# A change to a kernel

A Trainium2 kernel in raw Bass. Each change is traced through the code before it is run; then its result is given, and at the end why.

## The inputs

From the reference program:

~~~python
D_MODEL = 1024
BATCH = 1
SEQ = 1024
DEPTH = 1
D_MIX = 2 * D_MODEL
D_CONV = D_MIX // 2
D_LRU = D_MIX - D_CONV
CONV_GROUPS = 8
LRU_HEADS = 8
LRU_HEAD_DIM = D_LRU // LRU_HEADS
CONV_KERNEL = 31
SHORT_CONV = 4
LRU_C = 8.0
D_IN = 3 * D_CONV + 2 * D_LRU
EPS = 1e-6
GRID_W = 64
CTX_LEN = 256
N_MIXERS = 2
M_HEADS = 4
M_DV = D_MODEL // M_HEADS
M_DK = M_DV // 2
M_CHUNK = 128
M_PROJ = 2 * M_HEADS * M_DK + 2 * M_HEADS * M_DV + 4 * M_HEADS
F_GROUPS = 8
F_GROUP_DIM = D_MODEL // F_GROUPS
FFN_DIM = 2816
CONV_W = 3
_drawn_inputs = setup_inputs
def setup_inputs(seed=0):
    out = dict(first_inputs(seed))
    for name, value in second_inputs(seed + 1).items():
        if name != "x":
            out[name + "_2"] = value
    return out
def setup_inputs(seed=0):
    import zlib
    import numpy as np
    out = dict(_drawn_inputs(seed))
    spreads = {}
    factors = {'dw_b': 3.961,
     'cln_b': 6.651,
     'pw2_b': 3.675,
     'br': 8.0,
     'bi': 5.924,
     'ffn_conv_b_2': 7.823}
    for name, (base, spread) in spreads.items():
        noise = np.random.default_rng([zlib.crc32(name.encode()), seed]).standard_normal(out[name].shape)
        drawn = base * np.exp(spread * noise) if base else spread * noise
        out[name] = __import__('jax').numpy.asarray(drawn.astype(out[name].dtype))
    for name, factor in factors.items():
        out[name] = (out[name] * factor).astype(out[name].dtype)
    return out
~~~

## The kernel

This version passes the check below. Parts that the changes do not touch are left out, as marked.

~~~python
from contextlib import ExitStack
import concourse.bass as bass
from concourse import mybir
F32 = mybir.dt.float32
F32R = mybir.dt.float32r
ALU = mybir.AluOpType
ACT = mybir.ActivationFunctionType
ds = bass.ds
P = 128
EPS = 1e-6
BIG = 1e30
GRID = 64
def block_pair_kernel(nc, A, out):
    x, ctx = A["x"][0], A["ctx_2"][0]
    SEQ, D = x.shape
    CTX = ctx.shape[0]
    KD = D // P
    NT = SEQ // P
    NC = CTX // P
    TAPS = A["dw_w"].shape[1]
    SHORT = A["sc_w"].shape[1]
    FFN = A["ffn_down_w_2"].shape[1]
    KF = FFN // P
    HEADS, DK, DV = 4, P, D // 4
    ALL = CTX + SEQ
    NCH = ALL // P
    HQ = HEADS * DK
    MP = A["m_in_w_2"].shape[2]
    GATE_ROW = MP - 4 * HEADS
    LRU_C = 8.0
    LOG1P_TERMS = 9
    VW = DV + 1
    mod_w, w_in, pw2_w, w_out = A["mod_w"][0], A["w_in"][0], A["pw2_w"][0], A["w_out"][0]
    ada_w, m_in_w, m_out_w = A["ada_w_2"][0], A["m_in_w_2"][0], A["m_out_w_2"][0]
    up_w, down_w = A["ffn_up_w_2"][0], A["ffn_down_w_2"][0]
    def dram(name, shape):
        return nc.dram_tensor(name, shape, F32).ap()
    xT_d = dram("xT_d", [D, SEQ])
    ctxT_d = dram("ctxT_d", [D, CTX])
    lru_d = dram("lru_d", [D, SEQ])
    cs_d = dram("cs_d", [D, SEQ])
    x2_d = dram("x2_d", [D, SEQ])
    proj_d = dram("proj_d", [MP, ALL])
# ... lines 44 to 73 left out
    with ExitStack() as ctxs:
# ... lines 75 to 80 left out
        def share(total, *events):
            at_count = 0
# ... lines 83 to 91 stand in the diff
                        ("m2", "q2_ok", KD), ("mult_ok", "d_ok", KD), ("lx_sb", "s_ps", KD), ("ls_sb", "den_ps", KD), ("a_ok", "num_ps", KD),
                        ("rms0", "gate_ok", NT // 2 + 1), ("rms1", "hs_ok", NT // 2 + 1)):
            share(f"{a}_then_{b}", (a, n), (b, 0))
        share("pool_stage", ("msum_zero", 1), ("pads_zero", 2), ("xssq_zero", 1))
        def ev(name):
            name = shared.get(name, (name, 0))[0]
            if name not in sems:
                sems[name] = sem(name)
            return sems[name]
# ... lines 101 to 104 left out
        def at(name, n):
            return ev(name), n + (1 if name in BEGIN_AT_ONE else shared.get(name, (name, 0))[1])
        XH = sb("XH", [P, KD, SEQ], F32R)
        XL = sb("XL", [P, KD, SEQ], F32R)
        XCH = sb("XCH", [P, KD, CTX], F32R)
        XCL = sb("XCL", [P, KD, CTX], F32R)
        raw = [sb(f"raw{s}", [P, KD, P]) for s in range(2)]
        wh = [sb(f"wh{s}", [P, KD, P], F32R) for s in range(2)]
        wl = [sb(f"wl{s}", [P, KD, P], F32R) for s in range(2)]
        B1 = sb("B1", [P, KD, SEQ])
        B2 = sb("B2", [P, KD, SEQ])
        VP = SEQ + 32
        LP = SEQ + 4
        SCR = sb("SCR", [P, VP + LP + 5 * SEQ])
# ... lines 119 to 124 left out
        CA = sb("CA", [P, KD, 4])
        MOD = sb("MOD", [P, 3 * KD])
        ADA = sb("ADA", [P, 6 * KD, 2])
        SC = sb("SC", [P, 9, KD])
# ... lines 129 to 136 left out
        PS = [ctxs.enter_context(nc.psum_tensor(f"PS{b}", [P, SEQ], F32)) for b in range(4)]
        vpad = SCR[:, 0:VP]
        lxpad = SCR[:, VP:VP + LP]
        T = [SCR[:, 0:SEQ], SCR[:, VP:VP + SEQ]] + [SCR[:, VP + LP + SEQ * n:VP + LP + SEQ * (n + 1)] for n in range(5)]
        LS = T[0][:, 0:5 * 2 * HEADS * ALL // P].rearrange("p (q w) -> p q w", q=5)
        b2 = B2[:].rearrange("p k t -> p (k t)")
        b1 = B1[:].rearrange("p k t -> p (k t)")
        ls_t, sg_t, vc_t, th_t, cs_t = (b2[:, n * D:(n + 1) * D] for n in range(3, 8))
# ... lines 145 to 150 stand in the diff
            return PV[:, ds(k + col[name], 1)]
# ... lines 152 to 158 stand in the diff
            m = {}
# ... lines 160 to 176 left out
        NCOL = 3 * 2 * HEADS
        COLS = b1[:, end:end + NCH * NCOL].rearrange("p (c n) -> p c n", n=NCOL)
        ECOL = b2[:, end:end + NCH * 4 * HEADS].rearrange("p (c n) -> p c n", n=4 * HEADS)
        ROWS = b2[0:NCOL, n_loaded + HQ:n_loaded + HQ + ALL]
# ... lines 181 to 184 left out
        landed = [sem("landed0"), sem("landed1")]
        hi_done, lo_done, unit_used = sem("hi_done"), sem("lo_done"), sem("unit_used")
        taken = [sem("psum_taken0"), sem("psum_taken1")]
        gates_in = ev("gate_weights_landed")
        class Product:
            unit, tile = 0, 0
            def __init__(self, n, units=None, tiles=None):
                self.U, self.T, self.n = Product.unit, Product.tile, n
                Product.unit += units or n
                Product.tile += tiles or n
                self.end = Product.unit + 2
# ... lines 196 to 203 stand in the diff
        G7 = [Product(KD) for _ in down]
        LAST_UNIT = Product.unit
        def cols_of(w, k0, kc, c):
            return w[k0 * P:(k0 + kc) * P, :].rearrange("(k p) n -> p k n", p=P)[:, :, ds(c, P)]
# ... lines 208 to 210 left out
            def loop(self, i, n):
                self.base, self.i, self.n, self.k = self.base + self.k, i, n, 0
            def done(self, times):
                assert self.k == self.n, (self.k, self.n)
                self.base, self.i, self.n, self.k = self.base + self.n * times, 0, 0, 0
# ... lines 216 to 220 left out
            def link(self, ins):
                self.sig(ins)
                self.wait()
        def bc(a, n):
            return a.rearrange("p (h o) -> p h o", o=1).to_broadcast([a.shape[0], a.shape[1], n])
        def recurrence(eng, prepare, heads, step=None, steps=0):
            def pair(k, at4, seq, seq_next, more=True):
                nxt = at4 + 1
                if more:
                    prepare(k + nxt // 4, nxt % 4 // 2, nxt % 2, seq_next)
                heads(k, at4 // 2, at4 % 2, seq)
# ... lines 232 to 249 left out
        def _(sp):
            def unit(U, slot, src, kc=KD, counted=False):
                sp.wait_ge(lo_done, U + 1)
                if counted:
                    sp.sem_inc(ev("sp_passed"), 1)
                sp.dma_start(raw[slot][:, 0:kc, :], src).then_inc(landed[slot], 16)
# ... lines 256 to 330 left out
            with sp.Fori(0, KD // 2) as i:
                for s in range(2):
# ... lines 333 to 393 stand in the diff
                    row = (2 * q + d) * HEADS if q < 3 else NCOL + (2 * d + q - 3) * HEADS
# ... lines 395 to 401 stand in the diff
                if not isinstance(n, int) or n >= 2:
# ... lines 403 to 432 left out
            with sp.Fori(0, NT // 2 - 1) as i:
                for s in range(2):
                    sp.wait_ge(*at("hs_ok", 2 * i + s + 1))
# ... lines 436 to 446 stand in the diff
                    sp.wait_ge(*at("x3_sb", k - 1))
                sp.dma_start(T[k % 2], x2_d[k * P:(k + 1) * P, :]).then_inc(ev(f"x2_in{k % 2}"), 16)
            def act_store(j):
# ... lines 450 to 460 stand in the diff
            for g, (k0, kc) in enumerate(down):
                for k in range(kc):
                    if n >= 2:
                        sp.wait_ge(*at("xl_G7", n - 1))
                    sp.dma_start(T[4 + n % 2], act_d[(k0 + k) * P:(k0 + k + 1) * P, :]).then_inc(ev(f"act_in{n % 2}"), 16)
# ... lines 466 to 475 stand in the diff
                    sp.dma_start(out[0][ds(2 * P * i + s * P, P), :], T[2 + s]).then_inc(ev(f"fin_out{s}"), 16)
# ... lines 477 to 479 left out
        def _(pool):
# ... lines 481 to 536 left out
            def low_tiles(g, n=None):
                n = n or g.n
                if n >= 2:
                    with pool.Fori(0, n // 2) as i:
                        for s in range(2):
                            low(g.U + 1 + 2 * i + s, (g.U + 1 + s) % 2)
                if n % 2:
                    low(g.U + n, (g.U + n) % 2)
# ... lines 545 to 554 left out
            with pool.Fori(0, KD // 2) as i:
                for s in range(2):
                    low(G3.U + 1 + 2 * i + s, (G3.U + 1 + s) % 2)
                    pool.wait_ge(*at("sq_ok", 2 * i + s + 1))
# ... lines 559 to 566 stand in the diff
                m = M[d]["slots"][slot]
                pool.wait_ge(*at("w_ok", 2 * j + (2 * NC + d + 1)))
# ... lines 569 to 603 left out
        def _(act):
            step = Chain(act, "act_step")
            f = nc.scalar.activation
            def high(U, slot, kc=KD):
                act.wait_ge(landed[slot], U // 2 * 16 + 16)
                act.wait_ge(unit_used, U + 1)
                f(wh[slot][:, 0:kc, :], raw[slot][:, 0:kc, :], ACT.Copy).then_inc(hi_done, 1)
            def high_at(base, i, kc=KD):
# ... lines 612 to 631 stand in the diff
# ... lines 632 to 712 left out
            with act.Fori(0, KD) as j:
# ... lines 714 to 719 stand in the diff
                    act.wait_ge(unit_used, L1.end)
                f(XH[:, k, :], T[2 + k % 2], ACT.Copy).then_inc(ev("xh_G1"), 1)
            act.wait_ge(*at("vpad_ok", KD))
# ... lines 723 to 729 stand in the diff
# ... lines 730 to 734 left out
                step.link(f(T[2 + k % 2], B1[:, k, :], ACT.Silu, scale=pcol("cln_g", k), bias=pcol("cln_b", k)))
                if k == 0:
# ... lines 737 to 788 stand in the diff
# ... lines 789 to 821 left out
            def read_high(c, s, load=True):
# ... lines 823 to 825 left out
                f(XH[:, :, ds(P * c, P)], T[2 + s].rearrange("p (k t) -> p k t", k=KD), ACT.Copy).then_inc(ev("xh_r"), 1)
            for d in range(2):
# ... lines 828 to 833 stand in the diff
                step.loop(i, 2)
# ... lines 835 to 837 left out
# ... lines 838 to 846 stand in the diff
                    f(B1[:, ds(t, 1), :].rearrange("p a t -> p (a t)"), PS[b][:], ACT.Copy).then_inc(ev("y_sb"), 1)
                    act.wait_ge(*at("yssq_ok", t + 1))
                    f(T[3], PS[b][:], ACT.Square).then_inc(ev("ysq_ok"), 1)
# ... lines 850 to 855 stand in the diff
# ... lines 856 to 864 left out
            for k in range(KD):
                act.wait_ge(*at("h2_t", k + 1))
# ... lines 867 to 874 stand in the diff
                act.wait_ge(*at("ffn_silu", j))
                f(T[0], PS[b][:], ACT.Copy).then_inc(ev("g_sb"), 1)
                f(T[1], PS[b][:], ACT.Identity, scale=pcol("ffn_conv_w", j + KF), bias=pcol("ffn_conv_b_2", j)).then_inc(ev("g_sb"), 1)
                act.wait_ge(*at("g_sb", 2 * j + 2))
                act.sem_inc(taken[b], 1)
                high_at(G6.U + 2, j)
# ... lines 881 to 888 stand in the diff
                        act.wait_ge(unit_used, (G6 if g == 0 else G7[g - 1]).end)
# ... lines 890 to 899 stand in the diff
                        f(T[3], B1[:, t, :], ACT.Square).then_inc(ev("zsq_ok"), 1)
# ... lines 901 to 908 left out
        def _(pe):
            mm = nc.tensor.matmul
            def product(ps, w, kc, X, n, first=0):
                XHt, XLt = X
                step_n = min(n, 512)
                total, seen = 3 * kc, 0
                for k in range(kc):
                    for W, Y in ((wh[w], XHt), (wl[w], XHt), (wh[w], XLt)):
                        for c in range(0, n, step_n):
                            last = mm(ps[:, c:c + step_n], W[:, k, :], Y[:, k, c:c + step_n], start=(seen == 0), stop=(seen == total - 1))
                        seen += 1
                return last
            def tile(U, slot, ps, tk, nth, kc=KD, X=(XH, XL), n=SEQ):
# ... lines 922 to 935 stand in the diff
                last.then_inc(ev(event), 1)
            pe.sem_inc(unit_used, 2)
# ... lines 938 to 980 left out
            with pe.Fori(0, KD) as j:
# ... lines 982 to 1001 left out
                product(PS[2], 1, KD, (XH, XL), SEQ).then_inc(unit_used, 1)
# ... lines 1003 to 1030 stand in the diff
            pe.wait_ge(taken[1], G5.T // 2 + 1)
            pe.wait_ge(*at("gate_rows_in", 16))
            for c in range(NCH):
                last = nc.tensor.transpose(PS[1][:, NCOL * c:NCOL * (c + 1)], ROWS[:, P * c:P * (c + 1)], ident[0:NCOL, 0:NCOL])
# ... lines 1035 to 1083 left out
            with pe.Fori(0, NT // 2) as i:
                for s in range(2):
                    c = 2 * i + s
                    pe.wait_ge(*at("hn_ok", c + 1))
                    pe.wait_ge(*at(f"yT_free{s}", i))
                    for k in range(KD):
# ... lines 1090 to 1105 stand in the diff
            pe.wait_ge(*at("fin_ok", KD))
            for t in range(NT):
                if t >= 2:
                    pe.wait_ge(*at("fin_sb", t - 1))
                for k in range(KD):
                    last = nc.tensor.transpose(PS[t % 2][:, k * P:(k + 1) * P], B1[:, k, t * P:(t + 1) * P], ident[:])
                last.then_inc(ev("out_ps"), 1)
        @block.vector
        def _(dve):
# ... lines 1115 to 1129 left out
            V.tensor_copy(PV[:], PS[2][:, 0:NST * P]).then_inc(ev("pv"), 1)
# ... lines 1131 to 1161 left out
            dve.sem_inc(ev("pj"), 1)
# ... lines 1163 to 1167 left out
            dve.sem_inc(ev("mod_ok"), 1)
# ... lines 1169 to 1227 left out
            step.link(V.tensor_tensor(SC[:, 5, :], SC[:, 5, :], pvec("final_g", KD), ALU.mult))
# ... lines 1229 to 1231 left out
            dve.sem_inc(ev("sc_ok"), 1)
# ... lines 1233 to 1242 left out
            dve.sem_inc(ev("var_ok"), 1)
# ... lines 1244 to 1247 left out
                V.tensor_tensor(XL[:, k, :], T[2 + k % 2], XH[:, k, :].bitcast(F32), ALU.subtract).then_inc(ev("xl_G2"), 1)
# ... lines 1249 to 1253 left out
            def tiles(g, evac, n=None):
                with dve.Fori(0, g.n // 2) as i:
                    if n:
                        step.loop(i, 2 * n)
                    for s in range(2):
                        b = (g.T + s) % 2
                        dve.wait_ge(unit_used, 2 * i + (g.U + s + 3))
                        evac(2 * i + s, s, i, PS[b], taken[b])
                if n:
                    step.done(g.n // 2)
# ... lines 1264 to 1274 left out
                V.tensor_tensor(XL[:, k, :], B1[:, k, :], XH[:, k, :].bitcast(F32), ALU.subtract).then_inc(ev("xl_G3"), 1)
            def g3(t, s, i, ps, tk):
                row = B2[:, ds(t, 1), :].rearrange("p a t -> p (a t)")
                step.link(V.tensor_tensor(T[2], ps[:], row, ALU.add))
                dve.sem_inc(tk, 1)
                dve.wait_ge(*at(f"res_in{s}", 16 * i + 16))
# ... lines 1281 to 1314 stand in the diff
            stt(out=LS[:, 0, :], in0=LS[:, 0, :], scalar=0.0, in1=LS[:, 4, :], op0=ALU.min, op1=ALU.subtract).then_inc(ev("lf_sb"), 1)
# ... lines 1316 to 1321 stand in the diff
            reverse(RI, UN[0])
            reverse(RF, UN[1])
# ... lines 1324 to 1335 left out
            for q in range(5):
                reverse(UN[q], RQ[q])
# ... lines 1338 to 1344 stand in the diff
                step.link(V.memset(M[d]["C"], 0.0))
                step.link(V.memset(M[d]["va"][:, :, DV:VW], 1.0))
            dve.sem_inc(ev("rec_zero"), 1)
# ... lines 1348 to 1351 left out
            DEN = PS[0][:, SEQ - HEADS:SEQ]
# ... lines 1353 to 1362 left out
                V.tensor_tensor(w["kw"], PS[0][:, 0:HQ].rearrange("p (h n) -> p h n", h=HEADS), bc(col(ECOL, 1, n, d), P), ALU.mult).then_inc(ev("kw_ok"), 1)
# ... lines 1364 to 1367 left out
            def heads(k, slot, d, seq):
# ... lines 1369 to 1378 left out
                for h in range(HEADS):
                    dve.wait_ge(*at("dc_ps", HEADS * x + (h + 1)))
                    C = M[d]["C"][:, h, :]
# ... lines 1382 to 1436 left out
            dve.sem_inc(ev("n2_done"), 1)
# ... lines 1438 to 1473 left out
                    V.tensor_tensor(XL[:, k, :], T[4 + n % 2], XH[:, k, :].bitcast(F32), ALU.subtract).then_inc(ev("xl_G7"), 1)
# ... lines 1475 to 1507 left out
~~~

## The check

Each version is built for the chip and then run in the instruction-level simulator with its race detector on. The run must end, and the outputs must be finite and agree with the reference within bounds. A version can fail by a data race, a semaphore race, a deadlock, NaN or inf, wrong values, a read of memory that it has not written, or a refusal by the build. The simulator fills memory that was never written with NaN and refuses most reads of bytes that still belong to an earlier tile.

## Change 1, to the kernel above

~~~diff
--- before.py
+++ after.py
@@ -83,9 +83,9 @@
             for name, n in events:
                 shared[name] = (total, at_count)
                 at_count += n
-        share("x_high", ("xh_L1", KD), ("xh_G1", KD), ("xh_G2", KD), ("xh_G3", KD), ("xh_c", KD), ("xh_r", NT), ("xh_G6", KD), ("xh_G7", KF))
+        share("x_high", ("xh_L1", KD), ("xh_G1", KD), ("xh_G2", KD), ("xh_G3", KD), ("xh_c", KD), ("xh_Gx", KD), ("xh_r", NT), ("xh_G6", KD), ("xh_G7", KF))
         share("x_low", ("xl_L1", KD), ("xl_G1", KD), ("xl_G2", KD), ("xl_G3", KD), ("xl_c", KD), ("xl_Gx", KD), ("xl_r", NT), ("xl_G6", KD), ("xl_G7", KF))
-        share("dve_stage", *((n, 1) for n in ("stage_zero", "pv", "pj", "mod_ok", "sc_ok", "var_ok", "n1_ms", "x1_used", "lf_sb", "rows_sb", "rec_zero", "n2_done")))
+        share("dve_stage", *((n, 1) for n in ("stage_zero", "pv", "pj", "mod_ok", "sc_ok", "var_ok", "n1_ms", "lf_sb", "rows_sb", "rec_zero", "n2_done")))
         share("pe_stage", *((n, 1) for n in ("stage_ps", "mean_ps", "var_ps", "stat1_ps", "stat1_ps2", "stat2_ps", "stat3_ps", "stat4_ps")))
         share("act_stage", *((n, 1) for n in ("lam_e", "ln_sd", "n1_sd1", "n1_sd2", "f_e", "n2_sd", "n3_sd", "n4_sd")))
         for a, b, n in (("xsh", "w_ok", KD), ("xsl", "va_ok", KD), ("i_ok", "kw_ok", KD), ("r_ok", "t_ps", KD), ("th_ok", "e_ok", KD),
@@ -145,6 +145,7 @@
         ada_t = b2[:, 0:3 * D].rearrange("p (k n) -> p k n", k=KD)
         xsH = XCH[:].rearrange("p k t -> p (k t)")[:, 0:SEQ]
         xsL = XCL[:].rearrange("p k t -> p (k t)")[:, 0:SEQ]
+        cn = B1[:, 4:6, :].rearrange("p a (b t) -> p (a b) t", t=CTX)
         xs_t, r_t, i_t, a_t, msum_t = T[2:7]
         HN = T[4:6]
         def pcol(name, k=0):
@@ -152,7 +153,8 @@
         def pvec(name, n):
             return PV[:, col[name]:col[name] + n]
         RF, RI, RB, RM, RZ, RO = (b2[0:36, ALL * n:ALL * (n + 1)] for n in range(6))
-        UN = [b1[0:36, 2 * D + ALL * n:2 * D + ALL * (n + 1)] for n in range(4)] + [RB]
+        UN = [b1[0:36, ALL * n:ALL * (n + 1)] for n in range(2, 6)] + [RB]
+        stage = [b1[:, ALL * n:ALL * (n + 1)] for n in range(2)]
         RQ = [RI, RF, RO, RZ, RM]
         M = []
         for d, flat in enumerate((b1, b2)):
@@ -196,8 +198,10 @@
         L1 = Product(KD, 6 * KD, 4 * KD)
         G1a, G1b = Product(KD // 2), Product(KD // 2)
         G2, G3 = Product(KD), Product(KD)
-        GcG, Gc = Product(1), Product(3 * HQ // P)
         GxG, Gx = Product(1), Product(GATE_ROW // P)
+        Q_TILES, KV_TILES = HQ // P, (HQ + D) // P
+        PAIR = GxG.T % 2
+        STORES = [(1 + Gx.n - n + 1) // 2 for n in range(2)]
         G5 = Product(KD)
         G6 = Product(2 * KF)
         down = [(k, min(KD, KF - k)) for k in range(0, KF, KD)]
@@ -333,61 +337,67 @@
                     unit(G2.U + 2 * i + s, s, cols_of(pw2_w, 0, KD, 2 * P * i + s * P))
                     cs_load(2 * i + s, s, i)
             for s in range(2):
+                unit(G3.U + s, s, cols_of(w_out, 0, KD, s * P))
+            sp.wait_ge(*at("ctxT_out", 16 * NC))
+            sp.wait_ge(*at("xl_G3", KD))
+            sp.dma_start(cn, ctxT_d.rearrange("(k p) t -> p k t", p=P)).then_inc(ev("ctx_in"), 16)
+            for s in range(2):
                 sp.wait_ge(*at(f"cs_free{s}", KD // 2))
                 sp.wait_ge(*at(f"xT_out{s}", 16 * NT // 2))
-            with sp.Fori(0, KD // 2) as i:
-                for s in range(2):
-                    unit(G3.U + 2 * i + s, s, cols_of(w_out, 0, KD, 2 * P * i + s * P))
-                    sp.wait_ge(*at(f"res_free{s}", i))
-                    sp.dma_start(T[s], xT_d[ds(2 * P * i + s * P, P), :]).then_inc(ev(f"res_in{s}"), 16)
-            sp.wait_ge(*at("ctxT_out", 16 * NC))
-            sp.wait_ge(unit_used, G3.end)
-            sp.dma_start(B1[:, 2:4, :].rearrange("p a (b t) -> p (a b) t", t=CTX),
-                         ctxT_d.rearrange("(k p) t -> p k t", p=P)).then_inc(ev("ctx_in"), 16)
-            def proj_store(n, s, row, c0, c1):
-                sp.wait_ge(*at("proj_sb", n + 1))
-                sp.dma_start(proj_d[ds(row, P), c0:c1], B1[:, s, 0:c1 - c0]).then_inc(ev(f"proj_out{s}"), 16)
-            unit(GcG.U, 0, cols_of(m_in_w, 0, KD, MP - P))
-            unit(Gc.U, 1, cols_of(m_in_w, 0, KD, HQ))
-            sp.wait_ge(*at("proj_sb", 1))
-            sp.dma_start(proj_d[GATE_ROW:MP, 0:CTX], B1[P - 4 * HEADS:P, 0, 0:CTX]).then_inc(ev("proj_out0"), 16)
-            with sp.Fori(0, Gc.n // 2 - 1) as i:
-                for s in range(2):
-                    unit(Gc.U + 1 + 2 * i + s, s, cols_of(m_in_w, 0, KD, HQ + 2 * P * i + (1 + s) * P))
-                    proj_store(2 * i + s + 1, 1 - s, 2 * P * i + HQ + s * P, 0, CTX)
-            unit(Gc.U + Gc.n - 1, 0, cols_of(m_in_w, 0, KD, HQ + (Gc.n - 1) * P))
-            proj_store(Gc.n - 1, 1, HQ + (Gc.n - 2) * P, 0, CTX)
-            unit(GxG.U, 1, cols_of(m_in_w, 0, KD, MP - P))
-            proj_store(Gc.n, 0, HQ + (Gc.n - 1) * P, 0, CTX)
-            for k in range(KD):
-                sp.wait_ge(*at("x2_sb", k + 1))
-                sp.dma_start(x2_d[k * P:(k + 1) * P, :], T[2 + k % 2]).then_inc(ev(f"x2_out{k % 2}"), 16)
-            unit(Gx.U, 0, cols_of(m_in_w, 0, KD, 0))
-            sp.wait_ge(*at("proj_sb", Gc.n + 2))
-            sp.dma_start(proj_d[GATE_ROW:MP, CTX:ALL], B1[P - 4 * HEADS:P, 1, :]).then_inc(ev("proj_out1"), 16)
+                sp.dma_start(T[s], xT_d[s * P:(s + 1) * P, :]).then_inc(ev(f"res_in{s}"), 16)
+            with sp.Fori(0, KD // 2 - 1) as i:
+                for s in range(2):
+                    unit(G3.U + 2 + 2 * i + s, s, cols_of(w_out, 0, KD, 2 * P * i + (2 + s) * P))
+                    sp.wait_ge(*at(f"res_free{s}", i + 1))
+                    sp.dma_start(T[s], xT_d[ds(2 * P * i + (2 + s) * P, P), :]).then_inc(ev(f"res_in{s}"), 16)
+            def proj_unit(t, s):
+                unit(GxG.U + t, (GxG.U + s) % 2, cols_of(m_in_w, 0, KD, MP - P if isinstance(t, int) and t == 0 else t * P + -P))
+            def proj_store(t, s, ctx=False):
+                sp.wait_ge(*at("proj_sb", t + 1))
+                c0 = 0 if ctx else CTX
+                dst, src = (proj_d[GATE_ROW:MP, c0:ALL], stage[s][P - 4 * HEADS:P, c0:ALL]) if isinstance(t, int) and t == 0 else \
+                    (proj_d[ds(t * P + -P, P), c0:ALL], stage[s][:, c0:ALL])
+                sp.dma_start(dst, src).then_inc(ev(f"proj_out{s}"), 16)
+            for t in range(3):
+                proj_unit(t, t % 2)
+            sp.wait_ge(*at("x2_sb", KD))
+            sp.dma_start(x2_d.rearrange("(k p) t -> p k t", p=P), B2[:]).then_inc(ev("x2_out"), 16)
+            proj_store(0, 0, True)
             W = ALL // 16
             sp.wait_ge(*at("proj_out0", 16))
-            sp.wait_ge(*at("proj_out1", 16 * (1 + Gc.n // 2)))
-            sp.wait_ge(*at("proj_out0", 16 * (1 + Gc.n // 2)))
-            sp.wait_ge(*at("x1_used", 1))
             for d in range(2):
                 r = GATE_ROW + (2 * d + 1) * HEADS
                 sp.dma_start(LS[64 * d:64 * d + 64, 0, :], proj_d[r:r + HEADS, :].rearrange("h (a w) -> (h a) w", w=W)).then_inc(ev("f_in"), 16)
+            proj_unit(3, 1)
+            sp.wait_ge(*at("x2_out", 16))
             sp.dma_start(RI[0:HEADS, :], proj_d[GATE_ROW:GATE_ROW + HEADS, :]).then_inc(ev("rows_in"), 16)
             sp.dma_start(UN[0][32:32 + HEADS, :], proj_d[GATE_ROW + 2 * HEADS:GATE_ROW + 3 * HEADS, :]).then_inc(ev("rows_in"), 16)
+            proj_store(1, 1)
             sp.wait_ge(*at("lf_sb", 1))
             sp.dma_start(lf_d.rearrange("h (a w) -> (h a) w", w=W), LS[:, 0, :]).then_inc(ev("lf_out"), 16)
+            proj_unit(4, 0)
+            proj_store(2, 0)
             sp.wait_ge(*at("lf_out", 16))
             sp.dma_start(RF[0:HEADS, :], lf_d[0:HEADS, :]).then_inc(ev("rows_in"), 16)
             sp.dma_start(UN[1][32:32 + HEADS, :], lf_d[HEADS:2 * HEADS, :]).then_inc(ev("rows_in"), 16)
-            with sp.Fori(0, Gx.n // 2 - 1) as i:
-                for s in range(2):
-                    unit(Gx.U + 1 + 2 * i + s, 1 - s, cols_of(m_in_w, 0, KD, 2 * P * i + (1 + s) * P))
-                    proj_store(2 * i + s + Gc.n + 2, s, 2 * P * i + s * P, CTX, ALL)
-            unit(Gx.U + Gx.n - 1, 1, cols_of(m_in_w, 0, KD, (Gx.n - 1) * P))
-            unit(G5.U, 0, cols_of(m_out_w, 0, KD, 0))
-            proj_store(Gx.n - 2 + Gc.n + 2, 0, (Gx.n - 2) * P, CTX, ALL)
-            proj_store(Gx.n - 1 + Gc.n + 2, 1, (Gx.n - 1) * P, CTX, ALL)
+            for t in range(5, Q_TILES + 3):
+                proj_unit(t, t % 2)
+                proj_store(t - 2, t % 2)
+            first = Q_TILES + 1
+            with sp.Fori(0, KV_TILES // 2) as i:
+                for u in range(2):
+                    s = (first + u) % 2
+                    proj_unit(2 * i + (first + u + 2), s)
+                    proj_store(2 * i + (first + u), s, True)
+            first += KV_TILES
+            with sp.Fori(0, KD // 2 - 1) as i:
+                for u in range(2):
+                    s = (first + u) % 2
+                    proj_unit(2 * i + (first + u + 2), s)
+                    proj_store(2 * i + (first + u), s)
+            for t in range(Gx.n - 1, Gx.n + 1):
+                unit(GxG.U + t + 2, (GxG.U + t) % 2, cols_of(m_out_w, 0, KD, (t - Gx.n + 1) * P))
+                proj_store(t, t % 2)
             sp.wait_ge(*at("rows_sb", 1))
             for q, (f, b) in enumerate(zip(RQ, UN)):
                 for d, r in enumerate((f[0:HEADS, :], b[32:32 + HEADS, :])):
@@ -395,7 +405,7 @@
                     sp.dma_start(rows_d[row:row + HEADS, :], r).then_inc(ev("rows_out"), 16)
             sp.wait_ge(*at("rows_out", 16 * 10))
             for s in range(2):
-                sp.wait_ge(*at(f"proj_out{s}", 16 * (1 + (Gc.n + Gx.n) // 2)))
+                sp.wait_ge(*at(f"proj_out{s}", 16 * STORES[s]))
             sp.dma_start(ROWS, rows_d[0:NCOL, :]).then_inc(ev("gate_rows_in"), 16)
             def chunk_load(n, d, slot, outputs=True):
                 m = M[d]["slots"][slot]
@@ -436,11 +446,9 @@
                     read_load(2 * i + s + 2, s)
             with sp.Fori(0, (KD - 2) // 2) as i:
                 for s in range(2):
-                    unit(G5.U + 1 + 2 * i + s, 1 - s, cols_of(m_out_w, 0, KD, 2 * P * i + (1 + s) * P))
-            unit(G5.U + KD - 1, 1, cols_of(m_out_w, 0, KD, (KD - 1) * P))
+                    unit(G5.U + 2 + 2 * i + s, s, cols_of(m_out_w, 0, KD, 2 * P * i + (2 + s) * P))
             unit(G6.U, 0, cols_of(up_w, 0, KD, FFN))
-            for s in range(2):
-                sp.wait_ge(*at(f"x2_out{s}", 16 * KD // 2))
+            unit(G6.U + 1, 1, cols_of(up_w, 0, KD, 0))
             sp.wait_ge(*at("yT_ok", NT))
             for k in range(KD):
                 if k >= 2:
@@ -450,11 +458,11 @@
                 sp.wait_ge(*at("act_sb", j + 1))
                 sp.dma_start(act_d[ds(P * j, P), :], T[2]).then_inc(ev("act_out"), 16)
             with sp.Fori(0, KF - 1) as j:
-                unit(G6.U + 1 + 2 * j, 1, cols_of(up_w, 0, KD, P * j))
                 unit(G6.U + 2 + 2 * j, 0, cols_of(up_w, 0, KD, P * j + (FFN + P)))
+                unit(G6.U + 3 + 2 * j, 1, cols_of(up_w, 0, KD, P * j + P))
                 act_store(j)
-            unit(G6.U + 2 * KF - 1, 1, cols_of(up_w, 0, KD, (KF - 1) * P))
-            unit(G7[0].U, 0, cols_of(down_w, 0, KD, 0))
+            for s in range(2):
+                unit(G7[0].U + s, s, cols_of(down_w, 0, KD, s * P))
             act_store(KF - 1)
             n = 0
             sp.wait_ge(*at("act_out", 16 * KF))
@@ -466,10 +474,10 @@
                     n += 1
                 with sp.Fori(0, (KD - 2) // 2) as i:
                     for s in range(2):
-                        unit(G7[g].U + 1 + 2 * i + s, 1 - s, cols_of(down_w, k0, kc, 2 * P * i + (1 + s) * P), kc)
-                unit(G7[g].U + KD - 1, 1, cols_of(down_w, k0, kc, (KD - 1) * P), kc)
+                        unit(G7[g].U + 2 + 2 * i + s, s, cols_of(down_w, k0, kc, 2 * P * i + (2 + s) * P), kc)
                 if g + 1 < len(down):
-                    unit(G7[g + 1].U, 0, cols_of(down_w, down[g + 1][0], down[g + 1][1], 0), down[g + 1][1])
+                    for s in range(2):
+                        unit(G7[g + 1].U + s, s, cols_of(down_w, *down[g + 1], s * P), down[g + 1][1])
             with sp.Fori(0, NT // 2) as i:
                 for s in range(2):
                     sp.wait_ge(*at("fin_sb", 2 * i + s + 1))
@@ -559,8 +567,6 @@
                     pool.wait_ge(*at("ssq_ok", 2 * (2 * i + s) + 2))
                     tt(T[4], T[4], T[3], ALU.add).then_inc(ev("ssq_ok"), 1)
                     tt(T[6], T[6], T[5], ALU.add).then_inc(ev("ssq_ok"), 1)
-            low_tiles(GcG)
-            low_tiles(Gc)
             low_tiles(GxG)
             low_tiles(Gx)
             def q2(j, d, slot):
@@ -612,20 +618,21 @@
                 act.wait_ge(landed[base % 2], 16 * i + 16 * (base // 2 + 1))
                 act.wait_ge(unit_used, 2 * i + (base + 1))
                 f(wh[base % 2][:, 0:kc, :], raw[base % 2][:, 0:kc, :], ACT.Copy).then_inc(hi_done, 1)
-            def tiles(g, evac):
-                if g.n >= 2:
-                    with act.Fori(0, g.n // 2) as i:
-                        for s in range(2):
-                            high_at(g.U + 1 + s, i)
-                            if evac:
-                                act.wait_ge(unit_used, 2 * i + (g.U + s + 3))
-                                evac(2 * i + s, PS[(g.T + s) % 2], taken[(g.T + s) % 2])
-                if g.n % 2:
-                    t = g.n - 1
-                    high_at(g.U + t + 1, 0)
-                    if evac:
-                        act.wait_ge(unit_used, g.U + t + 3)
-                        evac(t, PS[(g.T + t) % 2], taken[(g.T + t) % 2])
+            def second(g, kc=KD):
+                high_at(g.U + 1, 0, kc)
+            def tiles(g, evac, opened=True, kc=KD, kc_next=KD):
+                def pair(i, first, kcs):
+                    for s in range(2):
+                        if not (first and s == 0):
+                            high_at(g.U + 1 + s, i, kcs[s])
+                        if evac:
+                            act.wait_ge(unit_used, 2 * i + (g.U + s + 3))
+                            evac(2 * i + s, PS[(g.T + s) % 2], taken[(g.T + s) % 2])
+                pair(0, opened, (kc, kc))
+                if g.n // 2 > 2:
+                    with act.Fori(1, g.n // 2 - 1) as i:
+                        pair(i, False, (kc, kc))
+                pair(g.n // 2 - 1, False, (kc, kc_next))
             act.wait_ge(*at("consts", 3))
             def token(i, s, transposed=True):
                 act.wait_ge(*at(f"tok_in{s}", 16 * i + 16))
@@ -714,6 +721,7 @@
                 step.loop(j, 2)
                 l1_act(j)
             step.done(KD)
+            second(G1a)
             for k in range(KD):
                 act.wait_ge(*at(f"lru_in{k % 2}", 16 * (k // 2 + 1)))
                 if k == 0:
@@ -723,7 +731,8 @@
             act.wait_ge(*at("cs_out", 16 * KD))
             act.wait_ge(*at("ada_used", 2 * KD))
             for g, k0 in ((G1a, 0), (G1b, KD // 2)):
-                tiles(g, lambda t, ps, tk: f(B2[:, ds(t + k0, 1), :].rearrange("p a t -> p (a t)"), ps[:], ACT.Copy).then_inc(tk, 1))
+                tiles(g, lambda t, ps, tk: f(B2[:, ds(t + k0, 1), :].rearrange("p a t -> p (a t)"), ps[:], ACT.Copy).then_inc(tk, 1), g is G1a)
+            second(G2)
             act.wait_ge(*at("var_ps", 1))
             f(T[3], PS[3][:], ACT.Sqrt, bias=eps[:]).then_inc(ev("ln_sd"), 1)
             for k in range(KD):
@@ -737,52 +746,64 @@
                     act.wait_ge(unit_used, G1b.end)
                 f(XH[:, k, :], T[2 + k % 2], ACT.Copy).then_inc(ev("xh_G2"), 1)
             tiles(G2, None)
+            second(G3)
             for k in range(KD):
                 act.wait_ge(*at("yconv_ok", KD))
                 act.wait_ge(unit_used, G2.end)
                 f(XH[:, k, :], B1[:, k, :], ACT.Copy).then_inc(ev("xh_G3"), 1)
-            with act.Fori(0, KD // 2) as i:
-                for s in range(2):
-                    high_at(G3.U + 1 + s, i)
+            act.wait_ge(*at("ctx_in", 16))
+            act.wait_ge(*at("sc_ok", 1))
+            for k in range(KD):
+                f(XCH[:, k, :], cn[:, k, :], ACT.Identity, scale=SC[:, 4, k:k + 1], bias=ADA[:, k, 1:2]).then_inc(ev("xh_c"), 1)
+            def x1_squares(i, opened=False):
+                for s in range(2):
+                    if not (opened and s == 0):
+                        high_at(G3.U + 1 + s, i)
                     t = 2 * i + s
                     act.wait_ge(*at("x1_ok", t + 1))
                     act.wait_ge(*at("ssq_ok", 2 * t + 2))
                     x1 = B2[:, ds(t, 1), :].rearrange("p a t -> p (a t)")
                     f(T[3], x1, ACT.Square).then_inc(ev("sq1"), 1)
                     f(T[5], x1, ACT.Square, scale=pcol("final_g", t)).then_inc(ev("sq_ok"), 1)
-            act.wait_ge(*at("ctx_in", 16))
-            act.wait_ge(*at("sc_ok", 1))
-            cn = B1[:, 2:4, :].rearrange("p a (b t) -> p (a b) t", t=CTX)
-            for k in range(KD):
-                f(XCH[:, k, :], cn[:, k, :], ACT.Identity, scale=SC[:, 4, k:k + 1], bias=ADA[:, k, 1:2]).then_inc(ev("xh_c"), 1)
-            act.wait_ge(*at("stat1_ps2", 1))
+            x1_squares(0, True)
+            with act.Fori(1, KD // 2) as i:
+                x1_squares(i)
+            high_at(Gx.U, 0)
+            act.wait_ge(*at("stat1_ps", 1))
             f(T[3], PS[2][:], ACT.Sqrt, bias=eps[:]).then_inc(ev("n1_sd1"), 1)
             act.wait_ge(*at("n1_ms", 1))
             f(T[3], T[1], ACT.Sqrt, bias=eps[:]).then_inc(ev("n1_sd2"), 1)
-            def proj_tiles(g, n0, width, bias, first=0, end=None, fn=ACT.Identity):
-                def one(t, par, u_wait, ps, tk, hi_args):
-                    s = (n0 + par) % 2
-                    high_at(*hi_args)
-                    act.wait_ge(unit_used, u_wait)
-                    act.wait_ge(*at(f"proj_out{s}", 8 * t + 8 * (n0 - s)))
-                    f(B1[:, s, 0:width], ps[:, 0:width], fn, bias=bias(t)).then_inc(ev("proj_sb"), 1)
-                    act.wait_ge(*at("proj_sb", t + (n0 + 1)))
-                    act.sem_inc(tk, 1)
-                end = end or g.n
-                if g.n >= 2:
-                    with act.Fori(first // 2, end // 2) as i:
-                        for s in range(2):
-                            one(2 * i + s, s, 2 * i + (g.U + s + 3), PS[(g.T + s) % 2], taken[(g.T + s) % 2], (g.U + 1 + s, i))
-                else:
-                    one(0, 0, g.U + 3, PS[g.T % 2], taken[g.T % 2], (g.U + 1, 0))
-            proj_tiles(GcG, 0, CTX, lambda t: pcol("gate_b"))
-            proj_tiles(Gc, 1, CTX, lambda t: pcol("m_in_b", t + HEADS))
-            proj_tiles(GxG, 1 + Gc.n, SEQ, lambda t: pcol("gate_b"))
-            act.wait_ge(*at("f_in", 32))
-            step.link(f(LS[:, 1, :], LS[:, 0, :], ACT.Abs))
-            f(LS[:, 1, :], LS[:, 1, :], ACT.Exp, scale=-1.0).then_inc(ev("f_e"), 1)
-            proj_tiles(Gx, 2 + Gc.n, SEQ, lambda t: pcol("m_in_b", t), 0, Gx.n - KD)
-            proj_tiles(Gx, 2 + Gc.n, SEQ, lambda t: pcol("m_in_b", t), Gx.n - KD, Gx.n, ACT.Sigmoid)
+            for k in range(KD):
+                act.wait_ge(*at("x2n", k + 1))
+                f(XH[:, k, :], T[4 + k % 2], ACT.Identity, bias=ADA[:, k, 0:1]).then_inc(ev("xh_Gx"), 1)
+            def proj(t, s, bias, ctx=False, fn=ACT.Identity):
+                b = (PAIR + s) % 2
+                act.wait_ge(unit_used, t + (GxG.U + 3))
+                act.wait_ge(*at(f"proj_out{s}", 8 * t + -8 * s))
+                if ctx:
+                    step.link(f(stage[s][:, 0:CTX], PS[2 + s][:, 0:CTX], fn, bias=bias))
+                f(stage[s][:, CTX:ALL], PS[b][:], fn, bias=bias).then_inc(ev("proj_sb"), 1)
+                act.wait_ge(*at("proj_sb", t + 1))
+                act.sem_inc(taken[b], 1)
+            def proj_pairs(first, n, ctx=False, fn=ACT.Identity):
+                with act.Fori(0, n // 2) as i:
+                    if ctx:
+                        step.loop(i, 2)
+                    for u in range(2):
+                        high_at(GxG.U + first + u + 1, i)
+                        proj(2 * i + (first + u), (first + u) % 2, pcol("m_in_b", 2 * i + (first + u - 1)), ctx, fn)
+                if ctx:
+                    step.done(n // 2)
+            proj(0, 0, pcol("gate_b"), True)
+            for t in range(1, Q_TILES + 1):
+                high_at(GxG.U + t + 1, 0)
+                proj(t, t % 2, pcol("m_in_b", t - 1))
+                if t == 1:
+                    act.wait_ge(*at("f_in", 32))
+                    step.link(f(LS[:, 1, :], LS[:, 0, :], ACT.Abs))
+                    f(LS[:, 1, :], LS[:, 1, :], ACT.Exp, scale=-1.0).then_inc(ev("f_e"), 1)
+            proj_pairs(Q_TILES + 1, KV_TILES, True)
+            proj_pairs(Q_TILES + KV_TILES + 1, KD, False, ACT.Sigmoid)
             act.wait_ge(*at("cols_sb", 1))
             f(ECOL, COLS[:, :, 2 * HEADS:NCOL], ACT.Exp).then_inc(ev("ecol"), 1)
             def weights(k, slot, d, seq):
@@ -828,6 +849,7 @@
                 act.wait_ge(*at(f"chunk_free{d}", NCH))
             gate_load(0, 0)
             gate_load(1, 1)
+            second(G5)
             read_ssq(0)
             read_ssq(1)
             with act.Fori(0, NT // 2 - 1) as i:
@@ -838,9 +860,10 @@
             step.done(NT // 2 - 1)
             read_high(NT - 2, 0, False)
             read_high(NT - 1, 1, False)
-            with act.Fori(0, KD // 2) as i:
-                for s in range(2):
-                    high_at(G5.U + 1 + s, i)
+            def y_tiles(i, opened=False):
+                for s in range(2):
+                    if not (opened and s == 0):
+                        high_at(G5.U + 1 + s, i)
                     t = 2 * i + s
                     b = (G5.T + s) % 2
                     act.wait_ge(unit_used, 2 * i + (G5.U + s + 3))
@@ -850,6 +873,10 @@
                     act.wait_ge(*at("y_sb", t + 1))
                     act.wait_ge(*at("ysq_ok", t + 1))
                     act.sem_inc(taken[b], 1)
+            y_tiles(0, True)
+            with act.Fori(1, KD // 2) as i:
+                y_tiles(i)
+            second(G6)
             act.wait_ge(*at("stat2_ps", 1))
             f(T[6], PS[2][:], ACT.Sqrt, bias=eps[:]).then_inc(ev("n2_sd"), 1)
             for k in range(KD):
@@ -867,8 +894,9 @@
                 if k == 0:
                     act.wait_ge(unit_used, G5.end)
                 f(XH[:, k, :], T[2 + k % 2], ACT.Identity, bias=ADA[:, 3 * KD + k, 0:1]).then_inc(ev("xh_G6"), 1)
-            with act.Fori(0, KF) as j:
-                high_at(G6.U + 1, j)
+            def ffn_tile(j, opened=False, kc_next=KD):
+                if not opened:
+                    high_at(G6.U + 1, j)
                 b = G6.T % 2
                 act.wait_ge(unit_used, 2 * j + (G6.U + 3))
                 act.wait_ge(*at("ffn_conv", j))
@@ -881,8 +909,12 @@
                 act.wait_ge(*at("ffn_conv", j + 1))
                 act.wait_ge(*at("act_sb", j))
                 f(T[3], T[1], ACT.Silu).then_inc(ev("ffn_silu"), 1)
+            ffn_tile(0, True)
+            with act.Fori(1, KF) as j:
+                ffn_tile(j)
             n = 0
             for g, (k0, kc) in enumerate(down):
+                second(G7[g], kc)
                 for k in range(kc):
                     act.wait_ge(*at(f"act_in{n % 2}", 16 * (n // 2 + 1)))
                     if k == 0:
@@ -890,10 +922,10 @@
                     f(XH[:, k, :], T[4 + n % 2], ACT.Copy).then_inc(ev("xh_G7"), 1)
                     n += 1
                 if g < len(down) - 1:
-                    tiles(G7[g], None)
+                    tiles(G7[g], None, True, kc, down[g + 1][1])
                 else:
                     for t in range(KD):
-                        if t < KD - 1:
+                        if 1 <= t < KD - 1:
                             high_at(G7[g].U + 1 + t, 0, kc)
                         act.wait_ge(*at("z_ok", (g + 1) * KD - KD + t + 1))
                         act.wait_ge(*at("zssq_ok", t + 1))
@@ -922,14 +954,24 @@
                 pe.wait_ge(lo_done, U + 3)
                 pe.wait_ge(tk, nth + 1)
                 product(ps, slot, kc, X, n).then_inc(unit_used, 1)
-            def tiles(g, **kw):
-                if g.n >= 2:
-                    with pe.Fori(0, g.n // 2) as i:
-                        for s in range(2):
-                            b = (g.T + s) % 2
-                            tile(2 * i + (g.U + s), (g.U + s) % 2, PS[b], taken[b], i + (g.T + s) // 2, **kw)
-                else:
-                    tile(g.U, g.U % 2, PS[g.T % 2], taken[g.T % 2], g.T // 2, **kw)
+            def opening(g, ready, kc=KD, before=0):
+                pe.wait_ge(lo_done, g.U + 4)
+                for s in range(2):
+                    pe.wait_ge(taken[(g.T + s) % 2], (g.T + s) // 2 + 1)
+                for k in range(kc):
+                    pe.wait_ge(*at(ready, before + k + 1))
+                    for s in range(2):
+                        w, ps = (g.U + s) % 2, PS[(g.T + s) % 2]
+                        for n, (W, Y) in enumerate(((wh[w], XH), (wl[w], XH), (wh[w], XL))):
+                            for c in range(0, SEQ, 512):
+                                last = mm(ps[:, c:c + 512], W[:, k, :], Y[:, k, c:c + 512], start=(k == 0 and n == 0), stop=(k == kc - 1 and n == 2))
+                        if k == kc - 1:
+                            last.then_inc(unit_used, 1)
+            def tiles(g, opened=True, **kw):
+                with pe.Fori(1 if opened else 0, g.n // 2) as i:
+                    for s in range(2):
+                        b = (g.T + s) % 2
+                        tile(2 * i + (g.U + s), (g.U + s) % 2, PS[b], taken[b], i + (g.T + s) // 2, **kw)
             def stat(ps, src, event):
                 for c in range(2):
                     last = mm(ps[:, 512 * c:512 * c + 512], avg[:], src[:, 512 * c:512 * c + 512], start=True, stop=True)
@@ -1003,28 +1045,43 @@
                 pe.wait_ge(unit_used, U + 8)
                 pe.sem_inc(ev("cs_ps"), 1)
                 ada(j, 1)
-            pe.wait_ge(*at("xl_G1", KD))
+            opening(G1a, "xl_G1")
             tiles(G1a)
             pe.wait_ge(*at("msum_ok", KD))
             pe.wait_ge(*at("cs_sb", KD))
             stat(PS[2], msum_t, "mean_ps")
-            tiles(G1b)
+            tiles(G1b, False)
             pe.wait_ge(*at("var_ok", 1))
             pe.wait_ge(*at("ada_sb", KD))
             stat(PS[3], T[5], "var_ps")
-            pe.wait_ge(*at("xl_G2", KD))
+            opening(G2, "xl_G2")
             tiles(G2)
-            pe.wait_ge(*at("xl_G3", KD))
+            opening(G3, "xl_G3")
             tiles(G3)
             pe.wait_ge(*at("ssq_ok", 2 * KD + 2))
             stat(PS[2], T[4], "stat1_ps")
             stat(PS[3], T[6], "stat1_ps2")
+            def ctx_product(s, w):
+                return product(PS[2 + s][:, 0:CTX], w, KD, (XCH, XCL), CTX)
+            pe.wait_ge(lo_done, GxG.U + 3)
             pe.wait_ge(*at("xl_c", KD))
-            for g in (GcG, Gc):
-                tiles(g, X=(XCH, XCL), n=CTX)
-            pe.wait_ge(*at("xl_Gx", KD))
-            tiles(GxG)
-            tiles(Gx)
+            pe.wait_ge(*at("n1_sd1", 1))
+            ctx_product(0, GxG.U % 2)
+            opening(GxG, "xl_Gx")
+            for t in range(2, Q_TILES + 1):
+                tile(GxG.U + t, (GxG.U + t) % 2, PS[(GxG.T + t) % 2], taken[(GxG.T + t) % 2], (GxG.T + t) // 2)
+            def proj_pairs(first, n, ctx):
+                with pe.Fori(0, n // 2) as i:
+                    for u in range(2):
+                        t = first + u
+                        b, w = (GxG.T + t) % 2, (GxG.U + t) % 2
+                        if ctx:
+                            pe.wait_ge(lo_done, 2 * i + (GxG.U + t + 3))
+                            pe.wait_ge(taken[b], i + ((GxG.T + t) // 2 + 1))
+                            ctx_product(t % 2, w)
+                        tile(2 * i + (GxG.U + t), w, PS[b], taken[b], i + (GxG.T + t) // 2)
+            proj_pairs(Q_TILES + 1, KV_TILES, True)
+            proj_pairs(Q_TILES + KV_TILES + 1, KD, False)
             DC = [PS[2][:, 512:512 + VW], PS[0][:, 512:512 + VW]]
             DEN = PS[0][:, SEQ - HEADS:SEQ]
             pe.wait_ge(taken[0], (G5.T + 1) // 2 + 1)
@@ -1090,16 +1147,29 @@
                         last = nc.tensor.transpose(PS[s][:, k * P:(k + 1) * P],
                                                    HN[s][:, k * P:(k + 1) * P], ident[:])
                     last.then_inc(ev("hT_ps"), 1)
-            pe.wait_ge(*at("xl_r", NT))
+            half = SEQ // 2
+            pe.wait_ge(lo_done, G5.U + 4)
+            for c in range(2):
+                pe.wait_ge(*at("xl_r", (c + 1) * NT // 2))
+                for s in range(2):
+                    if c == 0:
+                        pe.wait_ge(*at(f"yT_free{s}", NT // 2))
+                    w, ps = (G5.U + s) % 2, PS[(G5.T + s) % 2]
+                    for k in range(KD):
+                        for n, (W, Y) in enumerate(((wh[w], XH), (wl[w], XH), (wh[w], XL))):
+                            last = mm(ps[:, half * c:half * (c + 1)], W[:, k, :], Y[:, k, half * c:half * (c + 1)],
+                                      start=(k == 0 and n == 0), stop=(k == KD - 1 and n == 2))
+                    if c == 1:
+                        last.then_inc(unit_used, 1)
             tiles(G5)
             pe.wait_ge(*at("yssq_ok", KD + 1))
             stat(PS[2], T[4], "stat2_ps")
             pe.wait_ge(*at("xssq_ok", KD))
             stat(PS[3], T[5], "stat3_ps")
-            pe.wait_ge(*at("xl_G6", KD))
+            opening(G6, "xl_G6")
             tiles(G6)
             for g, (k0, kc) in enumerate(down):
-                pe.wait_ge(*at("xl_G7", k0 + kc))
+                opening(G7[g], "xl_G7", kc, k0)
                 tiles(G7[g], kc=kc)
             pe.wait_ge(*at("zssq_ok", KD + 1))
             stat(PS[2], T[0], "stat4_ps")
@@ -1281,34 +1351,36 @@
                 stt(out=row, in0=T[2], scalar=SC[:, 1, :][:, ds(t, 1)], in1=T[s], op0=ALU.mult, op1=ALU.add).then_inc(ev("x1_ok"), 1)
                 dve.wait_ge(*at("x1_ok", t + 1))
                 dve.sem_inc(ev(f"res_free{s}"), 1)
-            tiles(G3, g3, 1)
             dve.wait_ge(*at("ctx_in", 16))
-            cn = B1[:, 2:4, :].rearrange("p a (b t) -> p (a b) t", t=CTX)
             for k in range(KD):
                 tmp = T[2][:, 0:CTX]
                 step.link(V.tensor_scalar(tmp, cn[:, k, :], SC[:, 4, k:k + 1], ADA[:, k, 1:2], ALU.mult, ALU.add))
                 dve.wait_ge(*at("xh_c", k + 1))
                 V.tensor_tensor(XCL[:, k, :], tmp, XCH[:, k, :].bitcast(F32), ALU.subtract).then_inc(ev("xl_c"), 1)
                 dve.wait_ge(*at("xl_c", k + 1))
+            tiles(G3, g3, 1)
             dve.wait_ge(*at("n1_sd1", 1))
             step.link(V.reciprocal(T[0], T[3]))
+            dve.wait_ge(*at("stat1_ps2", 1))
             step.link(V.tensor_tensor(T[1], PS[3][:], T[0], ALU.mult))
             step.link(V.tensor_tensor(T[1], T[1], T[0], ALU.mult))
             dve.sem_inc(ev("n1_ms"), 1)
             dve.wait_ge(*at("n1_sd2", 1))
             step.link(V.reciprocal(T[2], T[3]))
             step.link(V.tensor_tensor(T[1], T[2], T[0], ALU.mult))
-            dve.wait_ge(unit_used, G3.end)
+            def x_low(k):
+                dve.wait_ge(*at("xh_Gx", k + 1))
+                stt(out=XL[:, k, :], in0=T[4 + k % 2], scalar=ADA[:, k, 0:1], in1=XH[:, k, :].bitcast(F32), op0=ALU.add, op1=ALU.subtract).then_inc(ev("xl_Gx"), 1)
             for k in range(KD):
                 if k >= 2:
-                    dve.wait_ge(*at(f"x2_out{k % 2}", 16 * (k // 2)))
-                stt(out=T[2 + k % 2], in0=B2[:, k, :], scalar=pcol("final_g", k), in1=T[0], op0=ALU.mult, op1=ALU.mult).then_inc(ev("x2_sb"), 1)
-                t, shift = T[4 + k % 2], ADA[:, k, 0:1]
-                step.link(stt(out=t, in0=B2[:, k, :], scalar=SC[:, 5, k:k + 1], in1=T[1], op0=ALU.mult, op1=ALU.mult))
-                step.link(V.tensor_scalar(XH[:, k, :], t, shift, None, ALU.add))
-                stt(out=XL[:, k, :], in0=t, scalar=shift, in1=XH[:, k, :].bitcast(F32), op0=ALU.add, op1=ALU.subtract).then_inc(ev("xl_Gx"), 1)
-                dve.wait_ge(*at("xl_Gx", k + 1))
-            dve.sem_inc(ev("x1_used"), 1)
+                    dve.wait_ge(*at("xl_Gx", k - 1))
+                stt(out=T[4 + k % 2], in0=B2[:, k, :], scalar=SC[:, 5, k:k + 1], in1=T[1], op0=ALU.mult, op1=ALU.mult).then_inc(ev("x2n"), 1)
+                dve.wait_ge(*at("x2n", k + 1))
+                if k >= 1:
+                    x_low(k - 1)
+            x_low(KD - 1)
+            for k in range(KD):
+                stt(out=B2[:, k, :], in0=B2[:, k, :], scalar=pcol("final_g", k), in1=T[0], op0=ALU.mult, op1=ALU.mult).then_inc(ev("x2_sb"), 1)
             dve.wait_ge(*at("f_in", 32))
             dve.wait_ge(*at("f_e", 1))
             log1p(LS[:, 1, :], LS[:, 2, :], LS[:, 3, :], LS[:, 4, :])
@@ -1316,6 +1388,7 @@
             def reverse(dst, src):
                 for a, b in ((0, CTX), (CTX, ALL)):
                     step.link(V.tensor_copy(dst[32:32 + HEADS, a:b], src[32:32 + HEADS, a:b][:, ::-1]))
+            dve.wait_ge(*at("x2_out", 16))
             step.link(V.memset(RZ, 1.0))
             step.link(V.memset(RZ.rearrange("p (c t) -> p c t", t=P)[:, :, 0:1], 0.0))
             dve.wait_ge(*at("rows_in", 64))
@@ -1338,7 +1411,7 @@
             dve.sem_inc(ev("rows_sb"), 1)
             dve.wait_ge(*at("rows_out", 16 * 10))
             for s in range(2):
-                dve.wait_ge(*at(f"proj_out{s}", 16 * (1 + (Gc.n + Gx.n) // 2)))
+                dve.wait_ge(*at(f"proj_out{s}", 16 * STORES[s]))
             dve.wait_ge(*at("cols_ps", 1))
             V.tensor_copy(COLS, PS[1][:, 0:NCH * NCOL].rearrange("p (c n) -> p c n", n=NCOL)).then_inc(ev("cols_sb"), 1)
             for d in range(2):
~~~

### Trace

1. Hunks in order.
 - Shares: `xh_Gx` joins `x_high`; `x1_used` leaves `dve_stage`.
 - Views: `cn` moves to B1 rows 4:6; `UN` starts at b1 column 2560; `stage` takes b1 columns 0:2560.
 - Products: GcG and Gc go; `PAIR` and `STORES` come.
 - SP: `cn` loads before G3; x2 leaves in one store from B2; projection loads and stores are rewritten; two opening units are prefetched for G5, G6 and G7.
 - Pool: two `low_tiles` calls go.
 - ACT: `second`, new `tiles`, XH for Gx, `proj`, `y_tiles`, `ffn_tile`.
 - PE: `opening` runs two tiles at once in PS[0] and PS[1]; context products go to PS[2] and PS[3].
 - DVE: context low part before G3; x2 scaled in place in B2; waits on `x2_out` and `STORES`.

2. Shared counters. ACT issues xh_G3, xh_c, xh_Gx, xh_r in that order, and the list agrees. DVE issues xl_G3, xl_c, xl_Gx. Every printed use of `x1_used` is removed. These counters hold.

3. B1 regions. `stage` covers columns 0:1280 and 1280:2560, and `UN` covers 2560:7680 of 8192. `cn` is 4096:6144 and overlaps UN[1], UN[2]. Can UN[1] be loaded before `cn` has been read? The UN[1] load follows `lf_sb`, a DVE event later than DVE's xl_c, which itself waited for ACT's xh_c. Before that, the `cn` load waits `xl_G3` at KD, and xl_G3 follows the xh_G3 reads of B1. Closed by those waits.

4. `opening`, run for G3. It waits lo_done G3.U+4, so both units are lowered, and takes `xl_G3` k by k. Each 512-column piece is one PSUM bank, with `start` only at k=0, n=0; by the Trainium skill's PSUM page a start clears bits within its own bank, so the four interleaved groups do not disturb each other. `unit_used` rises once per tile, at k=7. ACT's `second(G3)` waits unit_used G3.U+2, the end of G2, which needs nothing later from ACT. The order closes.

5. Gx operands. ACT writes XH after `high_at(Gx.U, 0)`, which waits unit_used Gx.U+1, the end of G3. `x_low` waits xh_Gx, and T[4+k%2] is rewritten only after xl_Gx of k-2. T[4] was PE's statistic source; DVE reaches x2n after `n1_sd1`, which followed `stat1_ps`. T[5] was squared data, consumed by Pool's ssq_ok before that statistic. No conflict here.

6. Context PSUM. `ctx_product(0, ...)` writes PS[2] after `n1_sd1`, ACT's read of it. The first PS[3] context write is t=5, after DVE's PS[3] read, which precedes xl_Gx. Later writes wait `taken[b]`, raised after tile t-2 was copied. ACT's read waits unit_used t+GxG.U+3, from a later PE matmul. Closed.

7. Projection counts. HQ=512, D=1024, MP=3088, GATE_ROW=3072, so Gx.n=24 and t runs 0 to 24. Q_TILES=4, KV_TILES=12, then 8 gate tiles. Even t gives 13 stores, odd t 12: STORES=[13, 12]. `proj_out{s}` waits 8t-8s: t=0→0, t=3→16, t=24→192, i.e. twelve earlier even stores. SP units go 0–2, 3, 4, 5–6, then 7–18, then 19–24. Does SP block on `lf_sb` before a unit that lf_sb needs? ACT reads `f_in` after proj(1), which needs units 0, 1, 2 only; those are already issued. No cycle.

8. Unit parity. Products start at zero: L1 takes 48 units; G1a is at 48, G1b 52, G2 56, G3 64, GxG 72, Gx 73, so G5.U = 97. In the passing code GcG and Gc added 13, giving G5.U = 110. Thus G5.U changes from even to odd. G6.U is 105 and G7[0].U is 149, odd too.

9. Who uses slots from true parity? ACT's `high_at` reads `raw[base % 2]` and waits `landed[base % 2]`; PE uses `(g.U + s) % 2`; Pool's `low_tiles` uses `(g.U + 1 + s) % 2`. The projection loads use `(GxG.U + t) % 2`: at t=23, unit 97 goes to slot 1; at t=24, unit 98 to slot 0. Those two agree.

10. The remaining G5 loads say `unit(G5.U + 2 + 2 * i + s, s, ...)`. At i=0, s=0 this is unit 99 into raw[0] with landed[0]; s=1 is unit 100 into raw[1]. ACT's y_tiles looks for 99 through `high_at(G5.U + 1 + s, i)`, at s=1: base 99, raw[1], landed[1] ≥ 16·50 = 800. Odd units 1 to 97 gave 784, so the load of unit 100 supplies 800. ACT converts unit 100's columns as unit 99. Likewise `high_at` for 100 waits landed[0] ≥ 816: units 0 to 98 gave 800 and the load of 99 supplies the rest. So the waits can be met; the first consequence is not a hang, but exchanged weight columns.

11. Does the guard still protect the buffer? `unit` waits `lo_done ≥ U + 1`, which shows unit U-2 lowered: the former owner of raw[U % 2], not of raw[s]. For U=99 it shows unit 97 lowered, in raw[1], while the DMA overwrites raw[0], which holds 98. ACT's `second(G5)` read of 98 comes early; where Pool lowers 98 is left out, so this trip stays only possible.

12. Middle trip, i=1, s=0: unit 101 goes to raw[0] after lo_done ≥ 102, unit "99" lowered from raw[1]. ACT's `high_at` for 100 then reads raw[0], and Pool's low does too. Those reads come after the lowering of 99 in lo_done order, and unit 101's DMA waits for neither. Does anything else order it? SP's loop contains only `unit`, with no other wait. So the write of 101 races the reads of raw[0]. Nothing closes this.

13. Last trip, i=2: units 103, 104 go to slots 0, 1 with the same fault. G6 repeats it: `unit(G6.U, 0, ...)` is unit 105 in slot 0, `unit(G6.U + 1, 1, ...)` is 106 in slot 1; G7 likewise.

14. Weighing. Everything through the projections closes. From unit 99 on, the constant slots oppose the parity that ACT, Pool and PE compute. The unguarded overwrite of raw[0] is met on every schedule as an unordered pair and precedes any output comparison; exchanged weights would also give wrong values. The forecast is a data race on the raw weight buffers in G5.

Verdict before the run: it fails with a data race (chance of passing: 4 in 100).

### Result

The version failed with a data race.

~~~text
RaceCondition: Single-core race (core 0)
READ(raw0) without proper synchronization with prior op WRITE(raw0) that updates landed0 to 816, but this READ only waited on landed0 >= 800. The prior op is SDMA packets on HWDGE queue of SP (qSPDynamicHW) engines 0,1,2,3,4,5,6,7,8,9,10,11,12,13,14,15 (#325 on engine 0).
Prior Instruction I-836 :  SP DMACopy out=[dt.float32@raw0_set:[[1024, 128], [128, 8], [1, 128]], R64[SP_bcreg0_lo:SP_bcreg0_hi]] in=[dt.float32@in_m_out_w_2_set:R[SP_tmp_834][[1024, 128], [131072, 8], [1, 128]], R64[SP_bcreg0_lo:SP_bcreg0_hi]] queue=qSPDynamicHW mode=Copy oob_is_err=True cce_op=AluOpType.bypass single_packet=False ant_dge_precooked=True  update:S[landed0]+=16
Current Instruction I-1372 :  PL TensorTensor wait:S[hi_done]>=R[Pool_tmp_1369] out=[dt.float32r@wl0_set:[[1024, 128], [1, 1024]]] in=[dt.float32@raw0_set:[[1024, 128], [1, 1024]], dt.float32@wh0_set:[[1024, 128], [1, 1024]]] op=AluOpType.subtract  update:S[lo_done]++1
~~~

## Trying a fix

Steps 10 and 11 found it. Unit 99 is `I-836`: it goes to `raw0` and brings `landed0` to 816. `I-1372` is Pool lowering unit 98 into `wl0`, covered by 800. Slots must follow unit parity in G5, G6 and G7; G5's `yT_free{s}` wait is given tile parity likewise.

~~~diff
--- before.py
+++ after.py
@@ -447,7 +447,7 @@
             with sp.Fori(0, (KD - 2) // 2) as i:
                 for s in range(2):
-                    unit(G5.U + 2 + 2 * i + s, s, cols_of(m_out_w, 0, KD, 2 * P * i + (2 + s) * P))
-            unit(G6.U, 0, cols_of(up_w, 0, KD, FFN))
-            unit(G6.U + 1, 1, cols_of(up_w, 0, KD, 0))
+                    unit(G5.U + 2 + 2 * i + s, (G5.U + s) % 2, cols_of(m_out_w, 0, KD, 2 * P * i + (2 + s) * P))
+            unit(G6.U, G6.U % 2, cols_of(up_w, 0, KD, FFN))
+            unit(G6.U + 1, (G6.U + 1) % 2, cols_of(up_w, 0, KD, 0))
             sp.wait_ge(*at("yT_ok", NT))
             for k in range(KD):
@@ -459,9 +459,9 @@
                 sp.dma_start(act_d[ds(P * j, P), :], T[2]).then_inc(ev("act_out"), 16)
             with sp.Fori(0, KF - 1) as j:
-                unit(G6.U + 2 + 2 * j, 0, cols_of(up_w, 0, KD, P * j + (FFN + P)))
-                unit(G6.U + 3 + 2 * j, 1, cols_of(up_w, 0, KD, P * j + P))
+                unit(G6.U + 2 + 2 * j, G6.U % 2, cols_of(up_w, 0, KD, P * j + (FFN + P)))
+                unit(G6.U + 3 + 2 * j, (G6.U + 1) % 2, cols_of(up_w, 0, KD, P * j + P))
                 act_store(j)
             for s in range(2):
-                unit(G7[0].U + s, s, cols_of(down_w, 0, KD, s * P))
+                unit(G7[0].U + s, (G7[0].U + s) % 2, cols_of(down_w, 0, KD, s * P))
             act_store(KF - 1)
             n = 0
@@ -475,8 +475,8 @@
                 with sp.Fori(0, (KD - 2) // 2) as i:
                     for s in range(2):
-                        unit(G7[g].U + 2 + 2 * i + s, s, cols_of(down_w, k0, kc, 2 * P * i + (2 + s) * P), kc)
+                        unit(G7[g].U + 2 + 2 * i + s, (G7[g].U + s) % 2, cols_of(down_w, k0, kc, 2 * P * i + (2 + s) * P), kc)
                 if g + 1 < len(down):
                     for s in range(2):
-                        unit(G7[g + 1].U + s, s, cols_of(down_w, *down[g + 1], s * P), down[g + 1][1])
+                        unit(G7[g + 1].U + s, (G7[g + 1].U + s) % 2, cols_of(down_w, *down[g + 1], s * P), down[g + 1][1])
             with sp.Fori(0, NT // 2) as i:
                 for s in range(2):
@@ -1154,5 +1154,5 @@
                 for s in range(2):
                     if c == 0:
-                        pe.wait_ge(*at(f"yT_free{s}", NT // 2))
+                        pe.wait_ge(*at(f"yT_free{(G5.T + s) % 2}", NT // 2))
                     w, ps = (G5.U + s) % 2, PS[(G5.T + s) % 2]
                     for k in range(KD):
~~~

With parity slots, `lo_done` at U+1 covers the previous owner, unit U-2, and each `landed` count names its own load: unit 99 then brings `landed1` to 800. G5.T is 81, so the opening writes PS[1] first and now waits `yT_free1` first. Unit counts do not change and no wait is added. The remaining risk is a left-out line with a fixed slot or bank in the FFN or down products, or a later fault that the race hid. Chance of passing: 80 in 100.

The patched version passed the check.

The run confirms the slots: with unit parity the race is gone and the outputs agree. That cures the fault; no wait is added, and the prefetches and paired openings stay. The patched version was not run on a chip. The `yT_free` hunk is not proven: the printed transposes do wait for `yT_free{s}` before they write PS[s], but whether it needs tile parity also rests on left-out evacuation lines. It swaps the order of two waits, so that the first write, to PS[1], waits for `yT_free1`, and nothing is given up.

## Why change 1 failed

The deciding rule comes from the code: `sp.wait_ge(lo_done, U + 1)` shows the units up to U-2 lowered, which frees slot U % 2, but it does not cover unit U-1 in the other slot. Unit 99 went to the slot that still held unit 98. Before the change, `1 - s` beside `G5.U + 1` fitted an even G5.U, and so the load went where that guard looked. On a chip nothing would hold the DMA of unit 99 off `raw0` until Pool has lowered unit 98, and ACT could take the wrong weight columns for unit 99 (not run).

The trace in hindsight. The forecast of a data race on the raw buffers in G5 was right. Steps 8 to 11 decided it, and their parities and counts hold.

Step 11 named the pair that the message reports, but held it "only possible" because the Pool lines are left out. The result settles that doubt. Step 12 then rested the finding on unit 101, a pair that the message does not show. It also put both reads of unit 100 after the lowering of unit 99. That holds for Pool's read, but ACT's `high_at` waits only for `landed` and `unit_used`, and neither shows unit 99 lowered. ACT's read is still unordered with the load of unit 101.

The exchanged columns of step 10 and the G6 and G7 slots of step 13 were not reached as separate failures. In the patched version every such slot follows the unit's parity.

To carry over. When a change adds or removes units in a numbered double-buffer stream, recount each later base's parity and test every literal slot in the loads against the slot its consumers compute, because the reuse guard protects only that slot's former owner.
